# A change to a kernel

A Trainium2 kernel in Tile for eight cores. Each change is traced through the code before it is run; then its result is given, and at the end why.

## The inputs

From the reference program:

~~~python
D_MODEL = 1024
BATCH = 1
SEQ = 256
DEPTH = 1
N_MIXERS = 3
N_LAYERS_A = len(range(0, DEPTH, N_MIXERS))
N_LAYERS_B = len(range(1, DEPTH, N_MIXERS))
N_LAYERS_C = len(range(2, DEPTH, N_MIXERS))
RMS_EPS = 1e-6
N_MOD = 6
FFN_HIDDEN = -(-8 * D_MODEL // (3 * 256)) * 256
NSA_HEAD_DIM = 64
NSA_HEADS = D_MODEL // NSA_HEAD_DIM
NSA_KV_GROUPS = 4
NSA_HEADS_PER_GROUP = NSA_HEADS // NSA_KV_GROUPS
CMP_LEN = 32
CMP_STRIDE = 16
CMP_HIDDEN = 2 * NSA_HEAD_DIM
SEL_LEN = 64
SEL_TOPK = 16
WINDOW = 512
NSA_Q_BLOCK = SEL_LEN
NSA_SCALE = NSA_HEAD_DIM ** -0.5
SEL_BIG = 1e9
NSA_IN = NSA_HEADS * NSA_HEAD_DIM + 6 * NSA_KV_GROUPS * NSA_HEAD_DIM + 3 * NSA_HEADS
RWKV_HEAD_DIM = 64
RWKV_HEADS = D_MODEL // RWKV_HEAD_DIM
DECAY_LORA = 64
AAA_LORA = 64
GATE_LORA = 128
RWKV_GN_EPS = 64e-5
POOL_WINDOWS = (2, 4, 8, 16)
POOL_GROUPS = len(POOL_WINDOWS)
POOL_GROUP_DIM = D_MODEL // POOL_GROUPS
kernel_name = "hybrid_nsa_rwkv7_pool_adaln_trunk"
~~~

The reference program's inputs, by name, type and shape, before any split over the cores:

~~~text
x: bfloat16 [1, 256, 1024]
c: bfloat16 [1, 1024]
ada_w: bfloat16 [1, 1024, 6144]
ada_b: bfloat16 [1, 6144]
norm_mix_w: bfloat16 [1, 1024]
norm_ffn_w: bfloat16 [1, 1024]
ffn_w_gate: bfloat16 [1, 1024, 2816]
ffn_w_up: bfloat16 [1, 1024, 2816]
ffn_w_down: bfloat16 [1, 2816, 1024]
nsa_w_in: bfloat16 [1, 1024, 2608]
nsa_cmp_pos: bfloat16 [1, 2, 32, 64]
nsa_cmp_w1: bfloat16 [1, 2, 2048, 128]
nsa_cmp_w2: bfloat16 [1, 2, 128, 64]
nsa_qk_norm: bfloat16 [1, 4, 64]
nsa_w_out: bfloat16 [1, 1024, 1024]
rwkv_mu: bfloat16 [0, 6, 1024]
rwkv_w_rkv: bfloat16 [0, 3, 1024, 1024]
rwkv_w0: bfloat16 [0, 1024]
rwkv_wd_a: bfloat16 [0, 1024, 64]
rwkv_wd_b: bfloat16 [0, 64, 1024]
rwkv_a0: bfloat16 [0, 1024]
rwkv_wa_a: bfloat16 [0, 1024, 64]
rwkv_wa_b: bfloat16 [0, 64, 1024]
rwkv_wg_a: bfloat16 [0, 1024, 128]
rwkv_wg_b: bfloat16 [0, 128, 1024]
rwkv_k_k: bfloat16 [0, 1024]
rwkv_k_a: bfloat16 [0, 1024]
rwkv_r_k: bfloat16 [0, 16, 64]
rwkv_ln_w: bfloat16 [0, 1024]
rwkv_ln_b: bfloat16 [0, 1024]
rwkv_w_out: bfloat16 [0, 1024, 1024]
pool_w: bfloat16 [0, 4, 256, 256]
pool_b: bfloat16 [0, 1024]
pool_scale: bfloat16 [0, 1024]
~~~

## The kernel

This version passes the check below.

~~~python
import numpy as np
import concourse.bass as bass
from concourse import mybir
BF = mybir.dt.bfloat16
F32 = mybir.dt.float32
FH = mybir.dt.float16
AF = mybir.ActivationFunctionType
OP = mybir.AluOpType
AX = mybir.AxisListType
G8 = [list(range(8))]
ALL = ("core_a", "core_b", "hbm")
NEG = -1.0e30
def input_shard_spec():
    return {
        "x": (None, ALL, None),
        "c": (None, ALL),
        "ada_w": (None, ALL, None),
        "norm_ffn_w": (None, ALL),
        "ffn_w_gate": (None, None, ALL),
        "ffn_w_up": (None, None, ALL),
        "ffn_w_down": (None, ALL, None),
        "nsa_cmp_w1": (None, "hbm", None, None),
        "nsa_cmp_pos": (None, "hbm", None, None),
        "nsa_w_out": (None, None, ALL),
    }
def kernel(tc, ins, outs):
    nc = tc.nc
    act = nc.scalar.activation
    acopy = nc.scalar.copy
    V = nc.vector
    P = nc.gpsimd
    mm = nc.tensor.matmul
    SYNC = mybir.DependencyInfo(mybir.DependencyClass.Sync, mybir.DependencyReason.DATA)
    slopes_np = np.array([[2.0 ** (-8.0 * (2 * r + h + 1) / 16.0) for h in range(2)] for r in range(8)], np.float32)
    slopes_d = nc.inline_tensor(slopes_np, name="alibi_slopes")
    with (
        tc.sbuf_pool(name="sb", bufs=1) as sb,
        tc.psum_pool(name="ps", bufs=7) as ps,
        tc.psum_pool(name="pw", bufs=1) as pwp,
        nc.allow_non_contiguous_dma(reason="weight slices"),
        nc.allow_low_precision(reason="bf16 operands"),
        tc.manual_schedule(),
    ):
        def T(shape, dt, name):
            return sb.tile(shape, dt, name=name)
        def PS(shape, dt=F32, name="p"):
            return ps.tile(shape, dt, name=name, tag="ps")
        def hold(dma, on):
            tc.add_manual_dep(dma.ins, on.ins.name, SYNC, reason="queue order")
        xna = [T([128, 8, 128], FH, "xna%d" % i) for i in range(2)]
        xta = T([128, 8, 32], BF, "xta")
        m_all = T([128, 8, 16], F32, "m_all")
        hall = T([128, 8, 16], BF, "hall")
        oall = [T([128, 8, 128], BF, "oall%d" % t) for t in range(2)]
        m2a = T([128, 8, 4], F32, "m2a")
        xs2 = [T([128, 8, 128 + t], BF, "xs2_%d" % t) for t in range(2)]
        ssa = [T([8, 128], F32, "ssa%d" % t) for t in range(2)]
        ya = [T([128, 8, 128], BF, "ya%d" % t) for t in range(2)]
        za = [T([128, 8, 128], BF, "za%d" % t) for t in range(2)]
        landing = xna + [xta, m_all, hall, m2a] + oall + xs2 + ssa + ya + za
        x_sb = T([32, 1024], BF, "x_sb")
        nc.sync.dma_start(out=x_sb[:], in_=ins["x"][0])
        nc.scalar.preload_act_table_set("natural_log_exp_and_others")
        ada_m = T([128, 2048], BF, "ada_m")
        nc.sync.dma_start(out=ada_m[:], in_=ins["ada_w"][0][:, 0:2048])
        c_sb = T([128, 1], BF, "c_sb")
        nc.scalar.dma_start(out=c_sb[:], in_=ins["c"][0].rearrange("(p o) -> p o", o=1))
        rows = T([56, 128], BF, "rows")
        nc.scalar.dma_start(out=rows[0:48, :], in_=ins["ada_b"][0].rearrange("(a b) -> a b", b=128))
        nc.scalar.dma_start(out=rows[48:56, :], in_=ins["norm_mix_w"][0].rearrange("(a b) -> a b", b=128))
        pid = nc.sync.partition_id()
        g64 = (pid // 2) * 64
        w_in = ins["nsa_w_in"][0].rearrange("(k p) c -> p k c", p=128)
        wc = T([128, 8, 64], BF, "wc")
        nc.sync.dma_start(out=wc[:], in_=w_in[:, :, bass.ds(g64 + (pid % 2) * 256 + 1024, 64)])
        wq = T([128, 8, 128], BF, "wq")
        for i in range(2):
            nc.sync.dma_start(out=wq[:, 4 * i:4 * i + 4, :], in_=w_in[:, 4 * i:4 * i + 4, bass.ds(pid * 128, 128)])
        slp = T([128, 2], F32, "slp")
        nc.sync.dma_start(out=slp[:], in_=slopes_d[bass.ds(pid, 1), :].broadcast_to([128, 2]))
        rowq = T([4, 128], BF, "rowq")
        V.memset(rowq[:], 0.0)
        qkn = ins["nsa_qk_norm"][0]
        pos8 = T([8, 256], BF, "pos8")
        ident = T([128, 128], BF, "ident")
        P.memset(ident[:], 1.0)
        P.affine_select(out=ident[:], in_=ident[:], compare_op=OP.is_equal, fill=0.0, base=0,
                        pattern=[[-1, 128]], channel_multiplier=1)
        jj = T([128, 256], F32, "jj")
        P.iota(jj[:], pattern=[[1, 256]], base=0, channel_multiplier=0, allow_small_or_imprecise_dtypes=True)
        jc = T([128, 16], F32, "jc")
        P.iota(jc[:], pattern=[[16, 16]], base=31, channel_multiplier=0, allow_small_or_imprecise_dtypes=True)
        identh = T([128, 128], FH, "identh")
        P.tensor_copy(identh[:], ident[:])
        wz = T([128, 512], BF, "wz")
        V.memset(wz[:], 0.0)
        om = T([128, 1], BF, "om")
        V.memset(om[:], 1.0 / 1024)
        ones8 = T([8, 128], F32, "ones8")
        V.memset(ones8[:], 1.0)
        eps = T([128, 1], F32, "eps")
        V.memset(eps[:], 1e-6)
        bd64 = T([128, 128], BF, "bd64")
        V.memset(bd64[:], 0.0)
        V.memset(bd64[0:64, 0:64], 1.0 / 64)
        V.memset(bd64[64:128, 64:128], 1.0 / 64)
        prc = T([128, 2, 2, 64], FH, "prc")
        V.memset(prc[:], 0.0)
        hvv = T([128, 192], BF, "hvv")
        V.memset(hvv[:], 0.0)
        hid = T([128, 16], BF, "hid")
        V.memset(hid[:], 0.0)
        pidv = nc.vector.partition_id()
        g2v = (pidv // 2) * 2
        wps = pwp.tile([128, 512], F32, name="wps")
        def warm(n, w=128):
            for _ in range(n):
                mm(wps[:, 0:w], lhsT=wz[:, 0:128], rhs=wz[:, 0:w], start=True, stop=True)
        with tc.collective(replica_groups=G8, shared_outs=[t[:] for t in landing], sems=len(landing)) as cc:
            sems = list(cc.sems)
            def gather(dst, src, **pat):
                sem = sems.pop()
                inc = cc.remote_dma_broadcast_einops(dst, src, remote_sem=sem, **pat)
                cc.wait_inc(sem, inc, acquire=[dst])
            warm(19)
            ss = T([32, 2], F32, "ss")
            xjk = T([32, 2, 512], BF, "xjk")
            V.tensor_tensor_reduce(out=xjk[:, 0, :], in0=x_sb[:, 0:512], in1=x_sb[:, 0:512], op0=OP.mult, op1=OP.add,
                                   scale=1.0 / 1024, scalar=1e-6, accum_out=ss[:, 0:1])
            act(xjk[:, 1, :], x_sb[:, 512:1024], AF.Square, scale=1.0 / 32, accum_out=ss[:, 1:2])
            ce = T([128, 1], F32, "ce")
            V.tensor_scalar(ce[:], c_sb[:], -80.0, None, op0=OP.max)
            rt = T([32, 1], F32, "rt")
            act(rt[:], ss[:, 1:2], AF.Ln, bias=ss[:, 0:1])
            act(rt[:], rt[:], AF.Exp, scale=-0.5)
            act(ce[:], ce[:], AF.Exp, scale=-1.0)
            warm(10)
            dg = T([32, 32], FH, "dg")
            V.tensor_scalar(dg[:], identh[0:32, 0:32], rt[:], None, op0=OP.mult)
            V.tensor_scalar(ce[:], ce[:], 1.0, None, op0=OP.add)
            V.reciprocal(ce[:], ce[:])
            cact = T([128, 1], BF, "cact")
            V.tensor_tensor(cact[:], ce[:], c_sb[:], OP.mult)
            pxn = PS([128, 2, 4, 32], F32, "pxn")
            for k in range(8):
                mm(pxn[:, k // 4, k % 4, :], lhsT=x_sb[:, k * 128:(k + 1) * 128], rhs=dg[:], start=True, stop=True)
            prow = PS([128, 64], BF, "prow")
            nc.tensor.transpose(prow[:, 0:56], rows[:], ident[0:56, 0:56])
            pm = PS([128, 16], F32, "pm")
            for j in range(16):
                mm(pm[:, j:j + 1], lhsT=ada_m[:, j * 128:(j + 1) * 128], rhs=cact[:], start=True, stop=True)
            cols = T([128, 56], F32, "cols")
            xn_own = T([128, 2, 128], FH, "xn_own")
            xn_op = V.tensor_copy(xn_own[:], pxn[:].rearrange("p a k f -> p a (k f)"))
            V.tensor_copy(cols[:], prow[:, 0:56])
            nmw = cols[:, 48:56]
            m_own = T([128, 16], F32, "m_own")
            V.scalar_tensor_tensor(m_own[:], cols[:, 0:16], 0.125, pm[:], op0=OP.mult, op1=OP.add)
            gather(m_all[:], m_own[:], repeat="R p f -> S p R f")
            for i in range(2):
                gather(xna[i][:], xn_own[:, i, :], repeat="R p f -> S p R f")
            bj = T([128, 2, 256], F32, "bj")
            bias0 = T([128, 2, 128], F32, "bias0")
            biasc = T([128, 2, 2, 16], F32, "biasc")
            warm(24)
            wk = T([128, 8, 128], BF, "wk")
            for i in range(2):
                d = nc.sync.dma_start(out=wk[:, :, 64 * i:64 * i + 64], in_=w_in[:, :, bass.ds(g64 + (1536 + 512 * i), 64)])
                hold(d, xn_op)
            nc.sync.dma_start(out=rowq[0:2, :].rearrange("p (a d) -> p a d", a=2),
                              in_=qkn[0:2, :].unsqueeze(1).broadcast_to([2, 2, 64]))
            nc.sync.dma_start(out=rowq[2:3, :], in_=qkn[2:4, :].rearrange("a d -> (a d)").unsqueeze(0))
            nc.sync.dma_start(out=pos8[:], in_=ins["nsa_cmp_pos"][0, 0].rearrange("(i a) d -> i (a d)", a=4))
            w1 = T([128, 8, 2, 128], BF, "w1")
            w_1 = ins["nsa_cmp_w1"][0, 0].rearrange("(lg p e) m -> p lg e m", p=128, e=2)
            for i in range(2):
                nc.sync.dma_start(out=w1[:, 4 * i:4 * i + 4, :, :], in_=w_1[:, 4 * i:4 * i + 4, :, :])
            wv = T([128, 8, 176], BF, "wv")
            nc.sync.dma_start(out=wv[:, :, 128:176], in_=w_in[:, :, 2560:2608])
            for i in range(2):
                nc.sync.dma_start(out=wv[:, :, 64 * i:64 * i + 64], in_=w_in[:, :, bass.ds(g64 + (1792 + 512 * i), 64)])
            w2 = T([128, 2, 64], BF, "w2")
            nc.sync.dma_start(out=w2[:], in_=ins["nsa_cmp_w2"][0].rearrange("a p d -> p a d"))
            nfw = T([128, 1], BF, "nfw")
            nc.sync.dma_start(out=nfw[:], in_=ins["norm_ffn_w"][0].rearrange("(p o) -> p o", o=1))
            xs = T([128, 8, 256], FH, "xs")
            mod = T([128, 16], F32, "mod")
            s1 = T([128, 8], F32, "s1")
            def xmod(k, eng):
                i = xna[k // 4][:, :, 32 * (k % 4):32 * (k % 4) + 32]
                o = xs[:, k, :].rearrange("p (r f) -> p r f", r=8)
                if eng is None:
                    act(o, i, AF.Identity, scale=s1[:, k:k + 1], bias=mod[:, k:k + 1])
                else:
                    eng.tensor_scalar(o, i, s1[:, k:k + 1], mod[:, k:k + 1], op0=OP.mult, op1=OP.add)
            wcd = T([128, 8, 2, 32], BF, "wcd")
            V.tensor_copy(wcd[:], wc[:].rearrange("p k (d e) -> p k e d", e=2))
            V.tensor_reduce(mod[:], m_all[:].rearrange("p r f -> p f r"), axis=AX.X, op=OP.add)
            V.scalar_tensor_tensor(s1[:], mod[:, 8:16], 1.0, nmw, op0=OP.add, op1=OP.mult)
            for k, eng in ((0, V), (1, None), (2, P), (3, V), (4, V), (5, None), (6, P), (7, V)):
                xmod(k, eng)
            KO = (0, 3, 1, 2, 4, 7, 5, 6)
            for h in range(2):
                P.tensor_scalar(bj[:, h, :], jj[:], slp[:, h:h + 1], None, op0=OP.mult)
            for h in range(2):
                P.affine_select(out=bias0[:, h, :], in_=bj[:, h, 0:128], compare_op=OP.is_ge, fill=NEG, base=0,
                                pattern=[[-1, 128]], channel_multiplier=1)
                P.affine_select(out=bj[:, h, 128:256], in_=bj[:, h, 128:256], compare_op=OP.is_ge, fill=NEG, base=0,
                                pattern=[[-1, 128]], channel_multiplier=1)
            P.memset(biasc[:, 1, :, 15:16], NEG)
            for h in range(2):
                for t in range(2):
                    n = 15 + (t == 0)
                    P.tensor_scalar(biasc[:, t, h, 0:n], jc[:, 0:n], slp[:, h:h + 1], None, op0=OP.mult)
                    P.affine_select(out=biasc[:, t, h, 0:n], in_=biasc[:, t, h, 0:n], compare_op=OP.is_ge, fill=NEG,
                                    base=128 * t - 31, pattern=[[-16, n]], channel_multiplier=1)
            pc = PS([64, 256], F32, "pc")
            pp = [PS([128, 256], F32, "pp%d" % i) for i in range(2)]
            def mq(i, n):
                k = KO[n]
                mm(pp[i][:], lhsT=(wk if i else wq)[:, k, :], rhs=xs[:, k, :], start=(n == 0), stop=(n == 7))
            for n, k in enumerate(KO):
                mm(pc[:], lhsT=wcd[:, k, :, :].rearrange("p e d -> p (e d)"), rhs=xs[:, k, :], start=(n == 0), stop=(n == 7))
            for n in range(8):
                mq(0, n)
            X = [T([128, 64], BF, "X%d" % e) for e in range(2)]
            for a in range(4):
                for e in range(2):
                    V.tensor_copy(X[e][32 * a:32 * a + 32, :], pc[32 * e:32 * e + 32, a:256:4])
            sqs = [T([128, 256], BF, "sq%d" % i) for i in range(2)]
            rs = [T([128, 256], F32, "r%d" % i) for i in range(2)]
            pns = {}
            def square(i):
                act(sqs[i][:], pp[i][:], AF.Square)
            def mean(i):
                pns[i] = PS([128, 256], F32, "pn%d" % i)
                mm(pns[i][:], lhsT=bd64[:], rhs=sqs[i][:], start=True, stop=True)
            def lnr(i):
                act(rs[i][:], pns[i][:], AF.Ln, bias=eps[:])
            def expr(i):
                act(rs[i][:], rs[i][:], AF.Exp, scale=-0.5)
            qn = T([128, 256], FH, "qn")
            qx = T([128, 256], FH, "qx")
            kn = T([128, 256], FH, "kn")
            ppos = PS([128, 2, 8], BF, "ppos")
            for e in range(2):
                nc.tensor.transpose(ppos[:, e, :], pos8[:].rearrange("p (a e) -> p a e", e=2)[:, :, e], ident[0:8, 0:8])
            prq = PS([128, 4], BF, "prq")
            nc.tensor.transpose(prq[:], rowq[:], ident[0:4, 0:4])
            square(0)
            posT = T([128, 2, 8], BF, "posT")
            acopy(posT[:], ppos[:])
            qkw = T([128, 4], F32, "qkw")
            acopy(qkw[:], prq[:])
            qw8 = T([128, 1], F32, "qw8")
            V.tensor_scalar(qw8[:], qkw[:, 0:1], 0.125, None, op0=OP.mult)
            for n in range(4):
                mq(1, n)
            mean(0)
            lnr(0)
            for n in range(4, 8):
                mq(1, n)
            square(1)
            expr(0)
            ph = PS([128, 16], F32, "ph")
            def phid(lgs):
                for lg in lgs:
                    for e in range(2):
                        mm(ph[:, 0:15], lhsT=w1[:, lg, e, :], rhs=posT[:, e, lg:lg + 1].broadcast_to([128, 15]),
                           start=(lg == 0 and e == 0), stop=False)
                        mm(ph[:, 0:15], lhsT=w1[:, lg, e, :], rhs=X[e][:, lg:lg + 57:4], start=False,
                           stop=(lg == 7 and e == 1))
            phid(range(0, 4))
            mean(1)
            phid(range(4, 8))
            lnr(1)
            V.scalar_tensor_tensor(qn[:], pp[0][:], qw8[:], rs[0][:], op0=OP.mult, op1=OP.mult)
            V.tensor_copy(qx[0:64, :], qn[64:128, :])
            V.tensor_copy(qx[64:128, :], qn[0:64, :])
            hv = T([128, 15], F32, "hv")
            V.tensor_scalar(hv[:], ph[:, 0:15], -9.0, None, op0=OP.max)
            h2 = T([128, 15], F32, "h2")
            V.tensor_tensor(h2[:], hv[:], hv[:], OP.mult)
            V.scalar_tensor_tensor(h2[:], h2[:], 1.0 / 0.044715, hv[:], op0=OP.add, op1=OP.mult)
            expr(1)
            act(h2[:], h2[:], AF.Exp, scale=-1.5957691216057308 * 0.044715)
            V.scalar_tensor_tensor(kn[:], pp[1][:], qkw[:, 2:3], rs[1][:], op0=OP.mult, op1=OP.mult)
            hid_near = V.tensor_scalar(h2[:], h2[:], 1.0, None, op0=OP.add)
            V.reciprocal(h2[:], h2[:])
            hid_op = V.tensor_tensor(hid[:, 0:15], h2[:], hv[:], OP.mult)
            gather(hall[:], hid[:], repeat="R p f -> S p R f")
            ada_f = T([128, 4096], BF, "ada_f")
            for i in range(2):
                d = nc.sync.dma_start(out=ada_f[:, i * 2048:(i + 1) * 2048],
                                      in_=ins["ada_w"][0][:, 2048 + i * 2048:4096 + i * 2048])
                if i == 1:
                    hold(d, hid_near)
            wo = T([128, 8, 128], BF, "wo")
            nc.sync.dma_start(out=wo[:], in_=ins["nsa_w_out"][0].rearrange("(k p) m -> p k m", p=128))
            wg = T([128, 8, 352], BF, "wg")
            wu = T([128, 8, 352], BF, "wu")
            wd = T([128, 3, 1024], BF, "wd")
            def load_gu(w, nm, i):
                return nc.sync.dma_start(out=w[:, 4 * i:4 * i + 4, :],
                                         in_=ins[nm][0][512 * i:512 * i + 512, :].rearrange("(k p) m -> p k m", p=128))
            load_gu(wg, "ffn_w_gate", 0)
            load_gu(wu, "ffn_w_up", 0)
            load_gu(wg, "ffn_w_gate", 1)
            nmx = T([128, 2, 2, 2], F32, "nmx")
            sums = T([128, 2, 2, 2], F32, "sums")
            cf = T([128, 2, 2, 2], F32, "cf")
            sneg = [T([128, 2, 2, 128 * (t + 1)], F32, "sn%d" % t) for t in range(2)]
            pr = [T([128, 2, 2, 128 * (t + 1)], FH, "pr%d" % t) for t in range(2)]
            ptk = T([128, 2, 4, 256], FH, "ptk")
            ptc = T([128, 2, 128], FH, "ptc")
            bias = [bias0, bj]
            def sc_mm(t):
                nk = 128 * (t + 1)
                qs = slice(t * 128, t * 128 + 128)
                scs = []
                for b in range(2):
                    bs = slice(64 * b, 64 * b + 64)
                    sc = PS([128, 2, nk], F32, "sc%d%d" % (t, b))
                    for h in range(2):
                        mm(sc[:, h, :], lhsT=(qn if h == b else qx)[bs, qs], rhs=kn[bs, 0:nk], start=True, stop=True)
                    scs.append(sc)
                return scs
            def soft(t, scs, b, hs=(0, 1)):
                for h in hs:
                    V.tensor_tensor_reduce(out=sneg[t][:, h, b, :], in0=scs[b][:, h, :], in1=bias[t][:, h, :], op0=OP.add,
                                           op1=OP.min, scale=-1.0, scalar=-0.5 * NEG,
                                           accum_out=nmx[:, t, b, h:h + 1])
            def expo(t, b, h):
                act(pr[t][:, h, b, :], sneg[t][:, h, b, :], AF.Exp, scale=-1.0, bias=nmx[:, t, b, h:h + 1],
                    accum_out=sums[:, t, b, h:h + 1])
            def coef(t):
                cv = cf[:, t, :, :]
                V.scalar_tensor_tensor(cv, sums[:, t, :, :], 1e-30, eg[:, t, 1:3, :], op0=OP.max, op1=OP.mult)
                return lambda: V.reciprocal(cv, cv)
            def scale(t, b, h):
                V.tensor_scalar(pr[t][:, h, b, :], pr[t][:, h, b, :], cf[:, t, b, h:h + 1], None, op0=OP.mult)
            pts = {}
            def trans(t, b):
                for h in range(2):
                    for kt in range(t + 1):
                        if b == 0 and h == 0:
                            pts[t, kt] = PS([128, 4, 128], FH, "pt%d%d" % (t, kt))
                        nc.tensor.transpose(pts[t, kt][:, 2 * h + b, :], pr[t][:, h, b, kt * 128:(kt + 1) * 128], identh[:])
            def trans_out(t, kt):
                (acopy if kt else V.tensor_copy)(ptk[:, kt, :, t * 128:(t + 1) * 128], pts[t, kt][:])
            def trans_c():
                ptp = PS([128, 2, 128], FH, "ptp")
                for t in range(2):
                    nc.tensor.transpose(ptp[:, t, :], prc[:, t, :, :].rearrange("p h n -> p (h n)"), identh[:])
                V.tensor_copy(ptc[:], ptp[:])
            def pv_out(t, vc):
                qs = slice(t * 128, t * 128 + 128)
                po = PS([128, 128], F32, "po%d" % t)
                for h in range(2):
                    hs = slice(64 * h, 64 * h + 64)
                    first = True
                    for kt in range(t + 1):
                        for b in range(2):
                            vs = slice(64 * b, 64 * b + 64)
                            mm(po[hs, :], lhsT=vv[:, kt, vs], rhs=ptk[:, kt, 2 * h + b, qs], start=first, stop=False)
                            first = False
                    mm(po[hs, :], lhsT=vc[:, h, :], rhs=ptc[:, t, :], start=False, stop=True)
                ot = T([128, 128], BF, "ot%d" % t)
                o = V.tensor_copy(ot[:], po[:])
                if t == 0:
                    hold(load_gu(wu, "ffn_w_up", 1), o)
                gather(oall[t][:], ot[:], repeat="R p f -> S p R f")
            vv = T([128, 2, 128], BF, "vv")
            eg = T([128, 2, 3, 2], F32, "eg")
            pvs = {}
            def values(t):
                pvs[t] = PS([128, 176], F32, "pv%d" % t)
                for k in range(8):
                    mm(pvs[t][:], lhsT=xs[:, k, t * 128:(t + 1) * 128], rhs=wv[:, k, :], start=(k == 0), stop=(k == 7))
            def gates_out(t):
                V.tensor_scalar(eg[:, t, :, :],
                                pvs[t][:, 128:176].rearrange("p (b h) -> p b h", b=3)[:, :, bass.ds(pidv * 2, 2)],
                                -80.0, None, op0=OP.max)
            def values_out(t):
                acopy(vv[:, t, :], pvs[t][:, 0:128])
            warm(8, 256)
            sc1 = sc_mm(1)
            sc0 = sc_mm(0)
            values(1)
            soft(1, sc1, 0)
            hk = T([128, 16], BF, "hk")
            V.tensor_copy(hk[:], hall[:, bass.ds(g2v, 1), :].rearrange("p o f -> p (o f)"))
            expo(1, 0, 0)
            expo(1, 0, 1)
            soft(1, sc1, 1, (0,))
            pkc = PS([64, 16], F32, "pkc")
            mm(pkc[:], lhsT=w2[:, 0, :], rhs=hk[:], start=True, stop=True)
            sqc = T([64, 16], BF, "sqc")
            kcs = T([64, 16], F32, "kcs")
            V.tensor_copy(kcs[:], pkc[:])
            V.tensor_copy(hvv[:, 64:80], hall[:, bass.ds(g2v + 1, 1), :].rearrange("p o f -> p (o f)"))
            V.tensor_tensor(sqc[:], kcs[:], kcs[:], OP.mult)
            soft(1, sc1, 1, (1,))
            pnc = PS([64, 16], F32, "pnc")
            mm(pnc[:], lhsT=bd64[0:64, 0:64], rhs=sqc[:], start=True, stop=True)
            values(0)
            expo(1, 1, 0)
            rc = T([64, 16], F32, "rc")
            act(rc[:], pnc[:], AF.Ln, bias=eps[0:64, :])
            gates_out(1)
            act(eg[:, 1, :, :], eg[:, 1, :, :], AF.Exp, scale=-1.0)
            act(rc[:], rc[:], AF.Exp, scale=-0.5)
            expo(1, 1, 1)
            values_out(1)
            soft(0, sc0, 0)
            V.tensor_scalar(eg[:, 1, :, :], eg[:, 1, :, :], 1.0, None, op0=OP.add)
            kcn = T([64, 16], FH, "kcn")
            V.scalar_tensor_tensor(kcn[:], kcs[:], qkw[0:64, 1:2], rc[:], op0=OP.mult, op1=OP.mult)
            soft(0, sc0, 1)
            gates_out(0)
            act(eg[:, 0, :, :], eg[:, 0, :, :], AF.Exp, scale=-1.0)
            scc = PS([128, 2, 2, 16], F32, "scc")
            for t in range(2):
                for h in range(2):
                    mm(scc[:, t, h, :], lhsT=(qx if h else qn)[0:64, t * 128:t * 128 + 128], rhs=kcn[:], start=True, stop=True)
            warm(5, 256)
            snc = T([128, 2, 2, 16], F32, "snc")
            mxc = T([128, 2, 2], F32, "mxc")
            smc = T([128, 2, 2], F32, "smc")
            inv1 = coef(1)
            V.tensor_tensor(snc[:], scc[:], biasc[:], OP.add)
            inv1()
            V.tensor_reduce(mxc[:], snc[:], axis=AX.X, op=OP.max)
            scale(1, 0, 0)
            V.scalar_tensor_tensor(snc[:], mxc[:].unsqueeze(3).broadcast_to([128, 2, 2, 16]), 0.5 * NEG, snc[:],
                                   op0=OP.max, op1=OP.subtract)
            expo(0, 0, 0)
            act(snc[:], snc[:], AF.Exp, scale=-1.0)
            expo(0, 0, 1)
            expo(0, 1, 0)
            scale(1, 0, 1)
            scale(1, 1, 0)
            scale(1, 1, 1)
            trans(1, 0)
            trans(1, 1)
            V.tensor_scalar(eg[:, 0, :, :], eg[:, 0, :, :], 1.0, None, op0=OP.add)
            V.tensor_reduce(smc[:], snc[:], axis=AX.X, op=OP.add)
            V.scalar_tensor_tensor(smc[:], smc[:], 1e-30, eg[:, :, 0, :], op0=OP.max, op1=OP.mult)
            pm2 = PS([128, 32], F32, "pm2")
            for j in range(32):
                mm(pm2[:, j:j + 1], lhsT=ada_f[:, j * 128:(j + 1) * 128], rhs=cact[:], start=True, stop=True)
            pvc = PS([128, 2, 64], F32, "pvc")
            for h in range(2):
                mm(pvc[:, h, :], lhsT=hvv[:, 64 - 64 * h:192 - 64 * h], rhs=w2[:, 1, :], start=True, stop=True)
            trans_out(1, 0)
            trans_out(1, 1)
            V.reciprocal(smc[:], smc[:])
            vc = T([128, 2, 64], BF, "vc")
            acopy(vc[:], pvc[:])
            values_out(0)
            expo(0, 1, 1)
            V.tensor_tensor(prc[:, :, :, 0:16], snc[:], smc[:].unsqueeze(3).broadcast_to([128, 2, 2, 16]), OP.mult)
            m2o = T([128, 8, 4], F32, "m2o")
            V.scalar_tensor_tensor(m2o[:].rearrange("p s j -> p j s"),
                                   cols[:, 16:48].rearrange("p (j s) -> p j s", j=4), 0.125,
                                   pm2[:].rearrange("p (j s) -> p j s", j=4), op0=OP.mult, op1=OP.add)
            gather(m2a[:], m2o[:], rearrange="R p S f -> S p R f")
            inv0 = coef(0)
            trans_c()
            inv0()
            scale(0, 0, 0)
            scale(0, 0, 1)
            pv_out(1, vc)
            scale(0, 1, 0)
            scale(0, 1, 1)
            trans(0, 0)
            trans(0, 1)
            pxt = PS([128, 8, 32], BF, "pxt")
            for k in range(8):
                nc.tensor.transpose(pxt[:, k, :], x_sb[:, k * 128:(k + 1) * 128], ident[0:32, 0:32])
            xt32 = T([128, 8, 32], BF, "xt32")
            acopy(xt32[:], pxt[:])
            gather(xta[:], xt32[:], rearrange="R p S f -> S p R f")
            xt_own = xta[:].rearrange("p r f -> p (r f)")
            trans_out(0, 0)
            xpre = T([128, 256], F32, "xpre")
            dgf = T([128, 128], BF, "dgf")
            xo = [T([128, 128 + t], BF, "xo%d" % t) for t in range(2)]
            pv_out(0, vc)
            m2 = T([128, 4], F32, "m2")
            V.tensor_reduce(m2[:], m2a[:].rearrange("p r f -> p f r"), axis=AX.X, op=OP.add)
            s2 = T([128, 1], F32, "s2")
            V.scalar_tensor_tensor(s2[:], m2[:, 2:3], 1.0, nfw[:], op0=OP.add, op1=OP.mult)
            gs = T([128, 1], F32, "gs")
            V.tensor_tensor(gs[:], m2[:, 0:1], s2[:], OP.mult)
            V.tensor_scalar(xpre[:], xt_own, s2[:], None, op0=OP.mult)
            acopy(xo[1][:, 128:129], m2[:, 1:2])
            x1b = T([128, 256], BF, "x1b")
            x1q = [T([128, 128], BF, "x1q%d" % t) for t in range(2)]
            def outproj(t):
                qs = slice(t * 128, t * 128 + 128)
                py = PS([128, 128], F32, "py%d" % t)
                for k in range(8):
                    mm(py[:], lhsT=wo[:, k, :], rhs=oall[t][:, k, :], start=(k == 0), stop=(k == 7))
                o = V.scalar_tensor_tensor(xo[t][:, 0:128], py[:], gs[:], xpre[:, qs], op0=OP.mult, op1=OP.add)
                gather(xs2[t][:], xo[t][:], repeat="R p f -> S p R f")
                V.scalar_tensor_tensor(x1b[:, qs], py[:], m2[:, 0:1], xt_own[:, qs], op0=OP.mult, op1=OP.add)
                act(x1q[t][:], x1b[:, qs], AF.Square)
            def sumsq(t):
                pss = PS([1, 128], F32, "pss%d" % t)
                mm(pss[:], lhsT=om[:], rhs=x1q[t][:], start=True, stop=True)
                ssr = T([1, 128], F32, "ssr%d" % t)
                o = acopy(ssr[:], pss[:])
                if t == 0:
                    d = nc.sync.dma_start(out=wd[:, 0:2, :],
                                          in_=ins["ffn_w_down"][0][0:256, :].rearrange("(j p) m -> p j m", p=128))
                    hold(d, o)
                    nc.sync.dma_start(out=wd[0:96, 2, :], in_=ins["ffn_w_down"][0][256:352, :])
                gather(ssa[t][:], ssr[:], repeat="R p f -> S (R p) f")
            NJ = (128, 128, 96)
            pgu = {}
            r2s = {}
            bgus = {}
            ats = [T([128, 3, 128], BF, "at%d" % t) for t in range(2)]
            xin = {1: xs2[1]}
            def gu(t, j, ks):
                if (t, j) not in pgu:
                    pgu[t, j] = PS([128, 2, 128 + t], F32, "pg%d%d" % (t, j))
                for i, w in enumerate((wg, wu)):
                    for k in ks:
                        mm(pgu[t, j][0:NJ[j], i, :], lhsT=w[:, k, j * 128:j * 128 + NJ[j]], rhs=xin[t][:, k, :],
                           start=(i == 0 and k == 0), stop=(i == 1 and k == 7))
            def rstd2(t):
                pr2 = pwp.tile([128, 512], F32, name="wps")
                mm(pr2[:, 0:128], lhsT=ones8[:], rhs=ssa[t][:], start=True, stop=True)
                l2 = T([128, 128], F32, "l2_%d" % t)
                act(l2[:], pr2[:, 0:128], AF.Ln, bias=eps[:])
                r2 = T([128, 128], F32, "r2_%d" % t)
                act(r2[:], l2[:], AF.Exp, scale=-0.5)
                r2s[t] = r2
            def ffn_act(t, j):
                n = NJ[j]
                pg = pgu[t, j]
                if t == 1:
                    bgus[j] = T([128, 2], F32, "bgu%d" % j)
                    V.tensor_copy(bgus[j][0:n, :], pg[0:n, :, 128])
                bgu = bgus[j]
                tt = T([128, 2, 128], F32, "tt%d%d" % (t, j))
                V.tensor_tensor(tt[0:n, :, :], pg[0:n, :, 0:128],
                                r2s[t][0:n, :].unsqueeze(1).broadcast_to([n, 2, 128]), OP.mult)
                e1 = T([128, 128], F32, "e1_%d%d" % (t, j))
                act(e1[0:n, :], tt[0:n, 0, :], AF.Silu, bias=bgu[0:n, 0:1])
                return lambda: V.scalar_tensor_tensor(ats[t][0:n, j, :], tt[0:n, 1, :], bgu[0:n, 1:2], e1[0:n, :],
                                                      op0=OP.add, op1=OP.mult)
            yp = [T([128, 8, 128], BF, "yp%d" % t) for t in range(2)]
            def down(t, m, on_act):
                pd = PS([128, 2, 128], F32, "pd%d%d" % (t, m))
                for mi in range(2):
                    c0 = (2 * m + mi) * 128
                    for j in range(3):
                        mm(pd[:, mi, :], lhsT=wd[0:NJ[j], j, c0:c0 + 128], rhs=ats[t][0:NJ[j], j, :], start=(j == 0),
                           stop=(j == 2))
                (acopy if on_act else V.tensor_copy)(yp[t][:, 2 * m:2 * m + 2, :], pd[:])
            H0, H1 = range(0, 4), range(4, 8)
            outproj(1)
            sumsq(1)
            outproj(0)
            gu(1, 0, H0)
            sumsq(0)
            gu(1, 1, H0)
            gu(1, 2, H0)
            rstd2(1)
            gu(1, 0, H1)
            rstd2(0)
            nc.scalar.preload_act_table(AF.Silu)
            gu(1, 1, H1)
            gu(1, 2, H1)
            V.tensor_scalar(dgf[:], ident[:], m2[:, 3:4], None, op0=OP.mult)
            xin[0] = xs2[0]
            for j in range(3):
                gu(0, j, range(8))
            f = [ffn_act(1, j) for j in range(3)]
            for j in range(3):
                f[j]()
            f = [ffn_act(0, 0), ffn_act(0, 1)]
            f[0]()
            f.append(ffn_act(0, 2))
            f[1]()
            f[2]()
            for m in range(4):
                down(1, m, m % 2 == 0)
            gather(ya[1][:], yp[1][:], rearrange="R p S f -> S p R f")
            for m in range(4):
                down(0, m, m % 2 == 0)
            gather(ya[0][:], yp[0][:], rearrange="R p S f -> S p R f")
            for t in (1, 0):
                qs = slice(t * 128, t * 128 + 128)
                pz = PS([128, 128], F32, "pz%d" % t)
                mm(pz[:], lhsT=x1b[:, qs], rhs=ident[:], start=True, stop=False)
                for r in range(8):
                    mm(pz[:], lhsT=ya[t][:, r, :], rhs=dgf[:], start=False, stop=(r == 7))
                zo = T([128, 128], BF, "zo%d" % t)
                V.tensor_copy(zo[:], pz[:])
                gather(za[t][:], zo[:], repeat="R p f -> S p R f")
                nc.sync.dma_start(out=outs[0][0][qs, :], in_=za[t][:].rearrange("p r f -> p (r f)"))
~~~

## The check

Each version is built for the chip and then run in the instruction-level simulator with its race detector on. The run must end, and the outputs must be finite and agree with the reference within bounds. A version can fail by a data race, a semaphore race, a deadlock, NaN or inf, wrong values, a read of memory that it has not written, or a refusal by the build. The simulator fills memory that was never written with NaN and refuses most reads of bytes that still belong to an earlier tile. Tile gives a tile its slot at its first write; tiles of one tag take their slots in the order in which the code first writes them, while other ready work may be reordered; a deadlock over slots is found when the kernel is built.

## Change 1, to the kernel above

~~~diff
--- before.py
+++ after.py
@@ -412,6 +412,7 @@
             act(rc[:], rc[:], AF.Exp, scale=-0.5)
             expo(1, 1, 1)
             values_out(1)
+            values_out(0)
             soft(0, sc0, 0)
             V.tensor_scalar(eg[:, 1, :, :], eg[:, 1, :, :], 1.0, None, op0=OP.add)
             kcn = T([64, 16], FH, "kcn")
@@ -446,35 +447,30 @@
             V.tensor_scalar(eg[:, 0, :, :], eg[:, 0, :, :], 1.0, None, op0=OP.add)
             V.tensor_reduce(smc[:], snc[:], axis=AX.X, op=OP.add)
             V.scalar_tensor_tensor(smc[:], smc[:], 1e-30, eg[:, :, 0, :], op0=OP.max, op1=OP.mult)
+            pvc = PS([128, 2, 64], F32, "pvc")
+            for h in range(2):
+                mm(pvc[:, h, :], lhsT=hvv[:, 64 - 64 * h:192 - 64 * h], rhs=w2[:, 1, :], start=True, stop=True)
             pm2 = PS([128, 32], F32, "pm2")
             for j in range(32):
                 mm(pm2[:, j:j + 1], lhsT=ada_f[:, j * 128:(j + 1) * 128], rhs=cact[:], start=True, stop=True)
-            pvc = PS([128, 2, 64], F32, "pvc")
-            for h in range(2):
-                mm(pvc[:, h, :], lhsT=hvv[:, 64 - 64 * h:192 - 64 * h], rhs=w2[:, 1, :], start=True, stop=True)
+            warm(2, 256)
             trans_out(1, 0)
             trans_out(1, 1)
             V.reciprocal(smc[:], smc[:])
             vc = T([128, 2, 64], BF, "vc")
             acopy(vc[:], pvc[:])
-            values_out(0)
             expo(0, 1, 1)
             V.tensor_tensor(prc[:, :, :, 0:16], snc[:], smc[:].unsqueeze(3).broadcast_to([128, 2, 2, 16]), OP.mult)
             m2o = T([128, 8, 4], F32, "m2o")
             V.scalar_tensor_tensor(m2o[:].rearrange("p s j -> p j s"),
                                    cols[:, 16:48].rearrange("p (j s) -> p j s", j=4), 0.125,
                                    pm2[:].rearrange("p (j s) -> p j s", j=4), op0=OP.mult, op1=OP.add)
+            trans_c()
+            inv0 = coef(0)
             gather(m2a[:], m2o[:], rearrange="R p S f -> S p R f")
-            inv0 = coef(0)
-            trans_c()
             inv0()
             scale(0, 0, 0)
             scale(0, 0, 1)
-            pv_out(1, vc)
-            scale(0, 1, 0)
-            scale(0, 1, 1)
-            trans(0, 0)
-            trans(0, 1)
             pxt = PS([128, 8, 32], BF, "pxt")
             for k in range(8):
                 nc.tensor.transpose(pxt[:, k, :], x_sb[:, k * 128:(k + 1) * 128], ident[0:32, 0:32])
@@ -482,18 +478,26 @@
             acopy(xt32[:], pxt[:])
             gather(xta[:], xt32[:], rearrange="R p S f -> S p R f")
             xt_own = xta[:].rearrange("p r f -> p (r f)")
+            pv_out(1, vc)
+            scale(0, 1, 0)
+            scale(0, 1, 1)
+            trans(0, 0)
+            trans(0, 1)
+            warm(3, 256)
+            m2 = T([128, 4], F32, "m2")
+            V.tensor_reduce(m2[:], m2a[:].rearrange("p r f -> p f r"), axis=AX.X, op=OP.add)
             trans_out(0, 0)
-            xpre = T([128, 256], F32, "xpre")
+            s2 = T([128, 1], F32, "s2")
+            V.scalar_tensor_tensor(s2[:], m2[:, 2:3], 1.0, nfw[:], op0=OP.add, op1=OP.mult)
             dgf = T([128, 128], BF, "dgf")
             xo = [T([128, 128 + t], BF, "xo%d" % t) for t in range(2)]
             pv_out(0, vc)
-            m2 = T([128, 4], F32, "m2")
-            V.tensor_reduce(m2[:], m2a[:].rearrange("p r f -> p f r"), axis=AX.X, op=OP.add)
-            s2 = T([128, 1], F32, "s2")
-            V.scalar_tensor_tensor(s2[:], m2[:, 2:3], 1.0, nfw[:], op0=OP.add, op1=OP.mult)
+            warm(6, 256)
             gs = T([128, 1], F32, "gs")
             V.tensor_tensor(gs[:], m2[:, 0:1], s2[:], OP.mult)
+            xpre = T([128, 256], F32, "xpre")
             V.tensor_scalar(xpre[:], xt_own, s2[:], None, op0=OP.mult)
+            V.tensor_scalar(dgf[:], ident[:], m2[:, 3:4], None, op0=OP.mult)
             acopy(xo[1][:, 128:129], m2[:, 1:2])
             x1b = T([128, 256], BF, "x1b")
             x1q = [T([128, 128], BF, "x1q%d" % t) for t in range(2)]
@@ -563,10 +567,12 @@
                 (acopy if on_act else V.tensor_copy)(yp[t][:, 2 * m:2 * m + 2, :], pd[:])
             H0, H1 = range(0, 4), range(4, 8)
             outproj(1)
+            warm(4, 256)
             sumsq(1)
             outproj(0)
+            warm(3, 256)
+            sumsq(0)
             gu(1, 0, H0)
-            sumsq(0)
             gu(1, 1, H0)
             gu(1, 2, H0)
             rstd2(1)
@@ -575,7 +581,6 @@
             nc.scalar.preload_act_table(AF.Silu)
             gu(1, 1, H1)
             gu(1, 2, H1)
-            V.tensor_scalar(dgf[:], ident[:], m2[:, 3:4], None, op0=OP.mult)
             xin[0] = xs2[0]
             for j in range(3):
                 gu(0, j, range(8))
@@ -596,6 +601,7 @@
             for t in (1, 0):
                 qs = slice(t * 128, t * 128 + 128)
                 pz = PS([128, 128], F32, "pz%d" % t)
+                warm(4, 256)
                 mm(pz[:], lhsT=x1b[:, qs], rhs=ident[:], start=True, stop=False)
                 for r in range(8):
                     mm(pz[:], lhsT=ya[t][:, r, :], rhs=dgf[:], start=False, stop=(r == 7))
~~~

### Trace

1. Hunks, in order.
 - `values_out(0)` moves up beside `values_out(1)`: ACT, `pvs[0]`, `vv[:, 0, :]`.
 - `pvc` now comes before `pm2` (tag "ps"); `warm(2, 256)` writes `wps`. `trans_c()` precedes `coef(0)`.
 - `pxt`, `xt32` and the `xta` gather move ahead of `pv_out(1, vc)`. `warm(3, 256)` is added, and the `m2` reduce goes before `trans_out(0, 0)`.
 - `warm(6, 256)` is added; `xpre` and `dgf` are made after `gs`.
 - `warm(4, 256)` and `warm(3, 256)` are added around the output projections, and `sumsq(0)` precedes `gu(1, 0, H0)`.
 - The old `dgf` write is removed.
 - `warm(4, 256)` is added in the final `for t in (1, 0)` loop, again on `wps`.

2. `values_out(0)`: is `pvs[0]` written by then? `values(0)` is called after the `pnc` matmul, earlier than the new place. `gates_out(0)` on VectorE still reads columns 128:176 later. ACT and VectorE reading one bank together would be a collision by the Trainium skill's PSUM page, but both reads are of one tracked tile, and Tile serializes same-bank pairs. `vv[:, 0, :]` is first read in `pv_out(1, vc)`, further down. Closed.

3. Slots of tag "ps", 7 banks. At `pvc`: `pts[1,0]`, `pts[1,1]` and `pvc` are live, and `pm2` makes four. `pv0` has been freed earlier than before. `ptp` follows once `trans_out(1, *)` and the `m2o` op have been written. Then come `pxt`, `po1`, `pts[0,0]` and `po0`, each with its evacuation close behind. Later, `py1, pss1, py0, pss0, pg10, pg11, pg12` are first written in that order; with `sumsq(0)` earlier, `pss0` has its reader `acopy(ssr[:], pss[:])` before `pg10`. The count stays under 7.

4. Softmax order: does `trans_c()` read a ready `prc`? The `V.tensor_tensor(prc[:, :, :, 0:16], ...)` line precedes it, and the rest of `prc` was memset. `coef(0)` reads `sums[:, 0]`, whose last writer `expo(0, 1, 1)` precedes it, and `eg[:, 0, 1:3]`, which had 1.0 added earlier. `inv0()` precedes `scale(0, 0, 0)`. Closed.

5. Gathers: the order becomes m2a, xta, oall[1], oall[0]. Each still pops one semaphore, the total equals `len(landing)`, and every core runs the same pops. VectorE now waits for `m2a` before `trans_out(0, 0)`. The sending of `m2a` depends on `m2o`, written earlier on every core, and on nothing after that wait. No cross-core cycle.

6. `m2`, `s2`, `gs`, `xpre`, `dgf`: `m2` is reduced before the `s2` line and before `dgf` takes `m2[:, 3:4]`. `nfw` was loaded long before. `dgf` is first read in the final loop. `xt_own` is bound before `xpre`. Closed.

7. The warms and `wps`. `wps = pwp.tile([128, 512], F32, name="wps")` comes from a pool with `bufs=1`. `rstd2` makes another tile there: `pr2 = pwp.tile([128, 512], F32, name="wps")`, the same tag. Who holds the single slot when? In the earlier version every `warm` stands before `rstd2(1)`, so `wps` is released, `pr2` of t=1 takes the slot, its `Ln` reads it, and `pr2` of t=0 follows. The warms added before `rstd2(1)` (2, 3, 6, 4, 3 matmuls) keep that shape.

8. The last ones do not. `warm(4, 256)` in the loop calls `mm(wps[:, 0:w], ...)` on the outer `wps`, four times for t=1 and four for t=0, after both `rstd2` calls. The release of `wps` depends on all its accessors, hence on the eighth of these matmuls. The `rstd2(1)` matmul into `pr2[:, 0:128]` is the first write of the next tile of that tag and needs the slot. It waits for a TensorE matmul that stands behind it on the same engine.

9. Can a second bank relieve it? The "ps" pool has 7 tiles of up to one bank each and `pwp` has one; the PSUM page gives 8 banks, and the slot count is fixed at 1 anyway. Can the late warms be hoisted? They need only `wz` and `wps`, so free reordering could run them early. The kernel is under `tc.manual_schedule()`, however, which points to the written order being kept on TensorE. In that order the t=1 loop matmuls also follow `ya[1]`, which comes through `r2s[1]` from the blocked matmul. The cycle is closed: `pr2` waits for the release of `wps`, which waits for the last warm, which stands behind `pr2`'s matmul.

10. Weighing: steps 2 to 6 show no wrong data. The fault of step 8 depends on no run-time timing, only on written order being kept, and would be met while the kernel is built, before any value exists. The forecast is a deadlock over the single `wps` slot. The remaining doubt is whether the scheduler may move the late warms ahead of `rstd2`.

Verdict before the run: it deadlocks (chance of passing: 9 in 100).

### Result

The version deadlocked.

~~~text
concourse.bass_interp.DeadlockException: Deadlock detected!
Tile wps_808 (needed by I-809, InstMatmult from kernel.py::539) is waiting for a slot of tag 'wps' (without tag= or offset=, a tile's tag is its name) of pool 'pw' (bufs=1); all of that tag's slots are held by wps_172.
If the tiles on a line above must be live at the same time, raise bufs= for their tag or give some of them another tag.
Core 0, ins I-811, InstActivation from kernel.py::541 deadlocked waiting for instruction I-809, InstMatmult from kernel.py::539 to complete in instruction I-811
Core 0, ins I-813, InstActivation from kernel.py::543 deadlocked waiting for instruction I-811, InstActivation from kernel.py::541 to complete in instruction I-813
Core 0, ins I-814, InstMatmult from kernel.py::535 deadlocked waiting for instruction I-809, InstMatmult from kernel.py::539 to start in instruction I-814
Core 0, ins I-815, InstMatmult from kernel.py::535 deadlocked waiting for instruction I-814, InstMatmult from kernel.py::535 to start in instruction I-815
Core 0, ins I-816, InstMatmult from kernel.py::535 deadlocked waiting for instruction I-815, InstMatmult from kernel.py::535 to start in instruction I-816
Core 0, ins I-820, InstMatmult from kernel.py::535 deadlocked waiting for instruction I-817, InstMatmult from concourse/ker
~~~

## Trying a fix

Step 8 found it: `wps_808`, needed by I-809, is `pr2` in `rstd2(1)`, and `wps_172` is the outer `wps`, held in pool `pw` by the late `warm(4, 256)`. One tile serving both uses needs no second slot and keeps every warm. The message is cut at I-820.

~~~diff
--- before.py
+++ after.py
@@ -536,5 +536,5 @@
                            start=(i == 0 and k == 0), stop=(i == 1 and k == 7))
             def rstd2(t):
-                pr2 = pwp.tile([128, 512], F32, name="wps")
+                pr2 = wps
                 mm(pr2[:, 0:128], lhsT=ones8[:], rhs=ssa[t][:], start=True, stop=True)
                 l2 = T([128, 128], F32, "l2_%d" % t)
~~~

Pool `pw` then has one tile, so nothing waits for a release behind itself. Tile orders each `Ln` after its matmul, and the next write of those columns after that `Ln`. No warm stands between a statistics matmul and its reader, and each matmul has `start=True`. The seven banks of tag `ps` are untouched. The remaining risk is a second fault in the reordered lines that the deadlock hid; steps 2 to 6 give no sign of one. Chance of passing: 91 in 100.

The patched version passed the check.

The run confirms that with `pr2 = wps` the build gets past the slot wait and the values pass; the patched version was not run on a chip. The patch cures the fault and keeps every warm. It adds little order: the late warms wait for the `Ln` of `rstd2(0)`, and the second `ones8` matmul already had to wait for the `Ln` before it. The reordered hunks passed together, and none was tested alone.

## Why change 1 failed

The rule is that with one slot, the next tile of a tag waits for the last access of the tile before it. It comes from the message and the code. The earlier kernel had the same `pr2` line and was protected because its last warm, `warm(5, 256)`, precedes `rstd2`, so the release of the outer tile never depended on a matmul behind the one that needed the slot.

On a chip. The build stops while the instructions are being ordered, so no program exists and nothing reaches a chip.

The trace in hindsight. The forecast was right, and step 8 decided it.

One statement in step 9 is false: "the t=1 loop matmuls also follow `ya[1]`". Of the thirteen matmuls in the t=1 trip, eight read `ya[1]`; the four warms read only `wz`, and one matmul reads `x1b` and `ident`. The cycle does not need that claim, since queue order on TensorE suffices.

Step 9 also inferred from `tc.manual_schedule()` that the written order is kept on TensorE. The failing run bears this out, because the outer tile still held its slot when `pr2` needed it: the late warms were not hoisted. That closes the doubt left in step 10. The pass of the patched version agrees with steps 2 to 6, which found no wrong data in the reordered lines.

To carry over. When a change adds a later use of an old tile, find every other tile of the same pool and tag and compare `bufs`: with one slot, no use of the old tile may wait for the next tile's first write, whether by standing behind it in the kept order of one engine or by needing data that comes through it.
